# PEER expert layer: ordering on the vector engine while per-token one-hot gate matrices are built in groups

A Trainium2 kernel in raw Bass, reviewed for correctness before it was run.

## The reference

~~~python
import math
import jax, jax.numpy as jnp
from jax import lax
import numpy as np
D_MODEL = 1024
BATCH = 1
SEQ = 512
DEPTH = 2
N_MEM = 256
D_MIX = D_MODEL
D_RWKV = D_MIX // 2
RW_HEAD = 64
RW_HEADS = D_RWKV // RW_HEAD
RW_W_RANK = 64
RW_A_RANK = 64
RW_G_RANK = 128
RW_V_RANK = 32
RW_SPLITS = [D_RWKV, 2 * D_RWKV, 3 * D_RWKV, 3 * D_RWKV + RW_W_RANK, 3 * D_RWKV + RW_W_RANK + RW_A_RANK]
RW_COLS = 3 * D_RWKV + RW_W_RANK + RW_A_RANK + RW_G_RANK
D_S5 = D_MIX - D_RWKV
S5_CH = 16
S5_GROUPS = D_S5 // S5_CH
S5_STATE = 64
D_IN = RW_COLS + D_S5
XA_HEADS = 4
XA_HEAD = D_MODEL // XA_HEADS
PEER_HEADS = 8
PEER_NKEYS = 128
PEER_N = PEER_NKEYS * PEER_NKEYS
PEER_DQ = 256
PEER_DHALF = PEER_DQ // 2
PEER_TOPK = 16
PEER_BLOCK = 128
RMS_EPS = 1e-6
GN_EPS = 64e-5
kernel_name = 'hybrid_rwkv7_s5_peer_memxattn'
def rmsnorm(x, g):
    xf = x.astype(jnp.float32)
    y = xf * lax.rsqrt(jnp.mean(xf * xf, axis=-1, keepdims=True) + RMS_EPS)
    return (y * g.astype(jnp.float32)).astype(x.dtype)
def token_shift(z):
    return jnp.pad(z[:, :-1], ((0, 0), (1, 0), (0, 0)))
def rwkv7_recurrence(r, decay, k, v, a_vec, b_vec):
    bsz, _, nh, n = r.shape
    def step(state, inp):
        r_t, w_t, k_t, v_t, a_t, b_t = inp
        sa = jnp.einsum('bhij,bhj->bhi', state, a_t)
        state = (state * w_t[:, :, None, :] + sa[..., :, None] * b_t[..., None, :]
                 + v_t[..., :, None] * k_t[..., None, :])
        return state, jnp.einsum('bhij,bhj->bhi', state, r_t)
    xs = tuple(jnp.swapaxes(t, 0, 1) for t in (r, decay, k, v, a_vec, b_vec))
    s0 = jnp.zeros((bsz, nh, n, n), jnp.float32)
    _, y = lax.scan(step, s0, xs)
    return jnp.swapaxes(y, 0, 1)
def rwkv7_mix(z, h, mu, w0, w2, a0, a2, g2, k_k, k_a, r_k, lnx_g, lnx_b, v_first, vres):
    f32 = jnp.float32
    bsz, s, _ = z.shape
    z = z + (token_shift(z) - z) * mu
    r, k, v, wd, ad, gd = jnp.split(z, RW_SPLITS, axis=-1)
    w = -jax.nn.softplus(-(w0 + jnp.tanh(wd) @ w2)) - 0.5
    decay = jnp.exp(-jnp.exp(w.astype(f32)))
    if vres is None:
        v_first = v
    else:
        v0, v1, v2 = vres
        v = v + (v_first - v) * jax.nn.sigmoid(v0 + (h @ v1) @ v2)
    a = jax.nn.sigmoid(a0 + ad @ a2)
    g = jax.nn.sigmoid(gd) @ g2
    def heads(t):
        return t.reshape(bsz, s, RW_HEADS, RW_HEAD).astype(f32)
    kk = heads(k * k_k)
    kk = kk / jnp.maximum(jnp.sqrt(jnp.sum(kk * kk, axis=-1, keepdims=True)), 1e-12)
    k = k * (1.0 + (a - 1.0) * k_a)
    rh, kh, vh, ah = heads(r), heads(k), heads(v), heads(a)
    y = rwkv7_recurrence(rh, heads(decay), kh, vh, -kk, kk * ah)
    mean = jnp.mean(y, axis=-1, keepdims=True)
    var = jnp.mean(jnp.square(y - mean), axis=-1, keepdims=True)
    y = ((y - mean) * lax.rsqrt(var + GN_EPS)).reshape(bsz, s, D_RWKV)
    y = y * lnx_g.astype(f32) + lnx_b.astype(f32)
    bonus = jnp.sum(rh * kh * r_k.astype(f32), axis=-1, keepdims=True) * vh
    out = (y + bonus.reshape(bsz, s, D_RWKV)) * g.astype(f32)
    return out.astype(z.dtype), v_first
def complex_affine_combine(e1, e2):
    a1r, a1i, b1r, b1i = e1
    a2r, a2i, b2r, b2i = e2
    ar = a2r * a1r - a2i * a1i
    ai = a2r * a1i + a2i * a1r
    wr, wi = a2r[:, None], a2i[:, None]
    br = wr * b1r - wi * b1i + b2r
    bi = wr * b1i + wi * b1r + b2i
    return ar, ai, br, bi
def s5_mix(u, a_re, a_im, log_dt, b_re, b_im, c_re, c_im, d_skip, glu_w, glu_b, out_g):
    f32 = jnp.float32
    bsz, s, _ = u.shape
    uf = u.astype(f32).reshape(bsz, s, S5_GROUPS, S5_CH)
    lam_re = jnp.minimum(a_re.astype(f32), -1e-4)
    lam_im = a_im.astype(f32)
    dt = jnp.exp(log_dt.astype(f32))[:, None]
    mag = jnp.exp(lam_re * dt)
    lb_re = mag * jnp.cos(lam_im * dt)
    lb_im = mag * jnp.sin(lam_im * dt)
    den = lam_re * lam_re + lam_im * lam_im
    c1_re = ((lb_re - 1.0) * lam_re + lb_im * lam_im) / den
    c1_im = (lb_im * lam_re - (lb_re - 1.0) * lam_im) / den
    br, bi = b_re.astype(f32), b_im.astype(f32)
    bb_re = c1_re[..., None] * br - c1_im[..., None] * bi
    bb_im = c1_re[..., None] * bi + c1_im[..., None] * br
    bu_re = jnp.einsum('bsgc,gpc->sbgp', uf, bb_re)
    bu_im = jnp.einsum('bsgc,gpc->sbgp', uf, bb_im)
    ar_seq = jnp.broadcast_to(lb_re, (s, S5_GROUPS, S5_STATE))
    ai_seq = jnp.broadcast_to(lb_im, (s, S5_GROUPS, S5_STATE))
    _, _, x_re, x_im = lax.associative_scan(complex_affine_combine, (ar_seq, ai_seq, bu_re, bu_im), axis=0)
    y = (jnp.einsum('sbgp,gcp->bsgc', x_re, c_re.astype(f32))
         - jnp.einsum('sbgp,gcp->bsgc', x_im, c_im.astype(f32)))
    y = y.reshape(bsz, s, D_S5) + d_skip.astype(f32) * uf.reshape(bsz, s, D_S5)
    y = jax.nn.gelu(y)
    y = y * jax.nn.sigmoid(y @ glu_w.astype(f32) + glu_b.astype(f32))
    return rmsnorm(y, out_g).astype(u.dtype)
def mem_cross_attention(h, m, wq, wk, wv, wo):
    bsz, s, _ = h.shape
    q = (h @ wq).reshape(bsz, s, XA_HEADS, XA_HEAD)
    k = (m @ wk).reshape(bsz, N_MEM, XA_HEADS, XA_HEAD)
    v = (m @ wv).reshape(bsz, N_MEM, XA_HEADS, XA_HEAD)
    sc = jnp.einsum('bshd,bmhd->bhsm', q, k).astype(jnp.float32) * (XA_HEAD ** -0.5)
    p = jax.nn.softmax(sc, axis=-1).astype(v.dtype)
    o = jnp.einsum('bhsm,bmhd->bshd', p, v).reshape(bsz, s, D_MODEL)
    return o @ wo
def peer_ffn(h, wq, keys, u_tab, v_tab):
    bsz, s, d = h.shape
    hb = h.reshape(-1, PEER_BLOCK, d)
    def block(hc):
        q = (hc @ wq).reshape(PEER_BLOCK, PEER_HEADS, 2, PEER_DHALF)
        sc = jnp.einsum('thcd,hckd->thck', q, keys).astype(jnp.float32)
        s1, i1 = lax.top_k(sc[:, :, 0], PEER_TOPK)
        s2, i2 = lax.top_k(sc[:, :, 1], PEER_TOPK)
        cand = (s1[..., :, None] + s2[..., None, :]).reshape(PEER_BLOCK, PEER_HEADS, PEER_TOPK * PEER_TOPK)
        cidx = (i1[..., :, None] * PEER_NKEYS + i2[..., None, :]).reshape(PEER_BLOCK, PEER_HEADS, PEER_TOPK * PEER_TOPK)
        top, pos = lax.top_k(cand, PEER_TOPK)
        eidx = jnp.take_along_axis(cidx, pos, axis=-1)
        gate = jax.nn.softmax(top, axis=-1)
        ue = jnp.take(u_tab, eidx, axis=0)
        act = jax.nn.gelu(jnp.einsum('thkd,td->thk', ue, hc).astype(jnp.float32))
        ve = jnp.take(v_tab, eidx, axis=0)
        return jnp.einsum('thk,thkd->td', (gate * act).astype(ve.dtype), ve)
    return lax.map(block, hb).reshape(bsz, s, d)
def setup_inputs(seed: int = 0) -> dict:
    key = jax.random.key(seed)
    ks = iter(jax.random.split(key, 48))
    L = DEPTH
    LV = max(DEPTH - 1, 0)
    f32 = jnp.float32
    def nrm(shape, scale):
        return scale * jax.random.normal(next(ks), shape, f32)
    def gain(shape):
        return 1.0 + nrm(shape, 0.02)
    def unif(shape, lo, hi):
        return jax.random.uniform(next(ks), shape, f32, lo, hi)
    n_idx = jnp.arange(S5_STATE, dtype=f32)
    return {
        'x': nrm((BATCH, SEQ, D_MODEL), 1.0),
        'mem': nrm((BATCH, N_MEM, D_MODEL), 1.0),
        'norm_mix': gain((L, D_MODEL)),
        'w_in': nrm((L, D_MODEL, D_IN), D_MODEL ** -0.5),
        'rw_mu': unif((L, RW_COLS), 0.0, 1.0),
        'rw_w0': unif((L, D_RWKV), -6.0, -1.0),
        'rw_w2': nrm((L, RW_W_RANK, D_RWKV), 0.3 * RW_W_RANK ** -0.5),
        'rw_a0': nrm((L, D_RWKV), 0.3),
        'rw_a2': nrm((L, RW_A_RANK, D_RWKV), 0.3 * RW_A_RANK ** -0.5),
        'rw_g2': nrm((L, RW_G_RANK, D_RWKV), RW_G_RANK ** -0.5),
        'rw_kk': 0.85 + nrm((L, D_RWKV), 0.02),
        'rw_ka': gain((L, D_RWKV)),
        'rw_rk': nrm((L, RW_HEADS, RW_HEAD), 0.1),
        'rw_v0': 1.0 + nrm((LV, D_RWKV), 0.1),
        'rw_v1': nrm((LV, D_MODEL, RW_V_RANK), D_MODEL ** -0.5),
        'rw_v2': nrm((LV, RW_V_RANK, D_RWKV), 0.3 * RW_V_RANK ** -0.5),
        'rw_lnx_g': gain((L, D_RWKV)),
        'rw_lnx_b': nrm((L, D_RWKV), 0.01),
        's5_a_re': -0.5 + nrm((L, S5_GROUPS, S5_STATE), 0.01),
        's5_a_im': math.pi * n_idx + nrm((L, S5_GROUPS, S5_STATE), 0.01),
        's5_log_dt': unif((L, S5_GROUPS), math.log(1e-3), math.log(1e-1)),
        's5_b_re': nrm((L, S5_GROUPS, S5_STATE, S5_CH), (2 * S5_CH) ** -0.5),
        's5_b_im': nrm((L, S5_GROUPS, S5_STATE, S5_CH), (2 * S5_CH) ** -0.5),
        's5_c_re': nrm((L, S5_GROUPS, S5_CH, S5_STATE), S5_STATE ** -0.5),
        's5_c_im': nrm((L, S5_GROUPS, S5_CH, S5_STATE), S5_STATE ** -0.5),
        's5_d': nrm((L, D_S5), 1.0),
        's5_glu_w': nrm((L, D_S5, D_S5), D_S5 ** -0.5),
        's5_glu_b': nrm((L, D_S5), 0.01),
        's5_out_g': gain((L, D_S5)),
        'w_out': nrm((L, D_MIX, D_MODEL), D_MIX ** -0.5),
        'norm_xa': gain((L, D_MODEL)),
        'norm_mem': gain((L, D_MODEL)),
        'xa_wq': nrm((L, D_MODEL, D_MODEL), D_MODEL ** -0.5),
        'xa_wk': nrm((L, D_MODEL, D_MODEL), D_MODEL ** -0.5),
        'xa_wv': nrm((L, D_MODEL, D_MODEL), D_MODEL ** -0.5),
        'xa_wo': nrm((L, D_MODEL, D_MODEL), D_MODEL ** -0.5),
        'norm_ffn': gain((L, D_MODEL)),
        'peer_wq': nrm((L, D_MODEL, PEER_HEADS * PEER_DQ), D_MODEL ** -0.5),
        'peer_keys': nrm((L, PEER_HEADS, 2, PEER_NKEYS, PEER_DHALF), PEER_DHALF ** -0.5),
        'peer_u': nrm((L, PEER_N, D_MODEL), D_MODEL ** -0.5),
        'peer_v': nrm((L, PEER_N, D_MODEL), PEER_HEADS ** -0.5),
        'norm_final': gain((D_MODEL,)),
    }
def reference(x, mem, norm_mix, w_in, rw_mu, rw_w0, rw_w2, rw_a0, rw_a2, rw_g2, rw_kk, rw_ka, rw_rk,
              rw_v0, rw_v1, rw_v2, rw_lnx_g, rw_lnx_b, s5_a_re, s5_a_im, s5_log_dt, s5_b_re, s5_b_im,
              s5_c_re, s5_c_im, s5_d, s5_glu_w, s5_glu_b, s5_out_g, w_out, norm_xa, norm_mem,
              xa_wq, xa_wk, xa_wv, xa_wo, norm_ffn, peer_wq, peer_keys, peer_u, peer_v, norm_final):
    v_first = None
    for l in range(DEPTH):
        h = rmsnorm(x, norm_mix[l])
        z = h @ w_in[l]
        z_rw, u_s5 = z[..., :RW_COLS], z[..., RW_COLS:]
        vres = None if l == 0 else (rw_v0[l - 1], rw_v1[l - 1], rw_v2[l - 1])
        y_rw, v_first = rwkv7_mix(z_rw, h, rw_mu[l], rw_w0[l], rw_w2[l], rw_a0[l], rw_a2[l], rw_g2[l],
                                  rw_kk[l], rw_ka[l], rw_rk[l], rw_lnx_g[l], rw_lnx_b[l], v_first, vres)
        y_s5 = s5_mix(u_s5, s5_a_re[l], s5_a_im[l], s5_log_dt[l], s5_b_re[l], s5_b_im[l],
                      s5_c_re[l], s5_c_im[l], s5_d[l], s5_glu_w[l], s5_glu_b[l], s5_out_g[l])
        x = x + jnp.concatenate([y_rw, y_s5], axis=-1) @ w_out[l]
        x = x + mem_cross_attention(rmsnorm(x, norm_xa[l]), rmsnorm(mem, norm_mem[l]),
                                    xa_wq[l], xa_wk[l], xa_wv[l], xa_wo[l])
        x = x + peer_ffn(rmsnorm(x, norm_ffn[l]), peer_wq[l], peer_keys[l], peer_u[l], peer_v[l])
    return rmsnorm(x, norm_final)
_drawn_inputs = setup_inputs
def setup_inputs(seed=0):
    import zlib
    import numpy as np
    out = dict(_drawn_inputs(seed))
    spreads = {}
    factors = {'rw_w2': 3.166,
     'rw_kk': 3.061,
     'rw_v0': 17.189,
     'rw_lnx_g': 2.769,
     'rw_lnx_b': 3.934,
     's5_a_re': 63.824,
     's5_glu_b': 4.47,
     'norm_xa': 4.951,
     'norm_mem': 4.515,
     'norm_final': 8.409,
     'rw_v1': 5.934,
     'rw_v2': 5.876,
     'norm_ffn': 2.792}
    for name, (base, spread) in spreads.items():
        noise = np.random.default_rng([zlib.crc32(name.encode()), seed]).standard_normal(out[name].shape)
        drawn = base * np.exp(spread * noise) if base else spread * noise
        out[name] = __import__('jax').numpy.asarray(drawn.astype(out[name].dtype))
    for name, factor in factors.items():
        out[name] = (out[name] * factor).astype(out[name].dtype)
    return out
~~~

## The kernel before

This version failed with a data race:

~~~text
RaceCondition: Single-core race (core 0)
WRITE(same_248) without proper synchronization with prior op READ(same_248) which is DVE instruction #1732, but this WRITE is only synchronized with DVE instructions through #1728.
Prior Instruction I-18502 : DVE TensorTensor out=[dt.bfloat16@onehot_gates1_250_set+4096:[[6144, 128], [1, 2048]]] in=[dt.bfloat16@same_248_set:[[2048, 128], [1, 2048]], dt.bfloat16@gate_parts_215_set+1040:[[1536, 128], [0, 128], [1, 16]]] op=AluOpType.mult  update:S[onehots_made]++1
Current Instruction I-18506 : DVE TensorTensor wait:S[gates_spread]>=4 out=[dt.bfloat16@same_248_set:[[2048, 128], [1, 2048]]] in=[dt.bfloat16@ramps_245_set:[[2048, 128], [1, 2048]], dt.bfloat16@route_214_set+544:[[1024, 128], [0, 128], [1, 16]]] op=AluOpType.is_equal  update:S[vec_step]++1
~~~

Parts that the change does not touch are left out, as marked.

~~~python
import math
from contextlib import ExitStack
import concourse.bass as bass
from concourse import mybir
F32 = mybir.dt.float32
BF16 = mybir.dt.bfloat16
F32R = mybir.dt.float32r
ALU = mybir.AluOpType
ACT = mybir.ActivationFunctionType
AX = mybir.AxisListType
P = 128
D = 1024
KD = D // P
T = 512
DEPTH = 2
N_MEM = 256
D_HALF = 512
KH = D_HALF // P
RW_TILES = 14
IN_TILES = 18
HEADS, HEAD = 8, 64
CH = 64
NCH = T // CH
TB = T // P
S5_PAIRS = 16
S5_C = 16
SC = 8
SN = T // SC
XA_HEADS, XA_HEAD = 4, 256
PH, NKEY, TOPK = 8, 128, 16
HALF_KEYS = NKEY // 2
RMS_EPS, GN_EPS = 1e-6, 64e-5
DECAY_SCALE = -math.exp(-0.5)
TWO_PI_HI, TWO_PI_LO = 6.28125, 2 * math.pi - 6.28125
PI_IN = 3.1415925
ROUND = 12582912.0
LOWEST = -3.0e38
VEC = {}
# ... lines 39 to 44 left out
NVEC = _at
FREEING = [f"{n}{b}" for b in range(2) for n in (
# ... lines 47 to 54 left out
class Program:
# ... lines 56 to 59 left out
    def counts(self, name):
        if name not in self.known:
            self.known[name] = Signal(self.ctx.enter_context(self.nc.semaphore(name)))
            self.known[name].base = int(name in FREEING)
        return self.known[name]
    def sbuf(self, name, shape, dt):
        self.made += 1
        return self.nc.sbuf_tensor(f"{name}_{self.made}", shape, dt)
    def psum(self, name, shape, dt):
        self.made += 1
        return self.nc.psum_tensor(f"{name}_{self.made}", shape, dt)
# ... lines 71 to 471 left out
LEVELS = 5
TOK, GRAM, LOW = 1, 2, 3
INNER = lambda level: 2 + 2 * level
OUTER = lambda level: 3 + 2 * level
AKV, XZ, RQ, Y, FH = 14, 15, 16, 17, 18
BATCHES = 18
V_GRAM, V_LOW = 1, 2
V_INNER = lambda level: 1 + 2 * level
V_OUTER = lambda level: 2 + 2 * level
V_RQ, V_F = 13, 14
V_BATCHES = 14
A_TOK, A_AKV, A_XZ, A_Y, A_H = 1, 2, 3, 4, 5
A_BATCHES = 5
# ... lines 485 to 1234 left out
NRAW, NSPLIT, NPS = 3, 3, 2
UPS_HEAD, UPS_BRIDGE = 8, 6
GROUP = 16
GROUPS = T // GROUP
SPILL = 32
SLAB = 16
SLABS = NKEY // SLAB
GBANKS = 6
QTILES = 2 * PH
UPS_GROUP = lambda g: 1 + g % 2
# ... lines 1245 to 1254 left out
STREAM = stream_order()
UPS = len(STREAM)
BRIDGE = 2 + (PH - 1) * (UPS_HEAD + 2) + UPS_HEAD
GROUP_AT = [BRIDGE + UPS_BRIDGE + sum(UPS_GROUP(i) for i in range(g)) for g in range(GROUPS + 1)]
# ... lines 1259 to 1283 left out
def peer_experts(pg, layer, h_high, h_low):
# ... lines 1285 to 1294 left out
    flipped, flip_taken = pg.counts("route_flipped"), pg.counts("route_flip_taken")
    onehots_made, spread, gates_taken = pg.counts("onehots_made"), pg.counts("gates_spread"), pg.counts("gates_taken")
    weighed, added, ramps_made = pg.counts("up_weighed"), pg.counts("down_added"), pg.counts("ramps_made")
    vec_step = pg.counts("vec_step")
    queries, tables = pg.dram["peer_wq"][layer], (pg.dram["peer_u"][layer], pg.dram["peer_v"][layer])
    acts, gates = pg.dram["acts"], pg.dram["gates"]
    with ExitStack() as ctx:
# ... lines 1302 to 1389 left out
        def _(pe):
# ... lines 1391 to 1397 left out
                                   (h_high[:, k, :], h_low[:, k, :]), k == 0, k == KD - 1)
                last.then_inc(summed.sem, 1)
            def score(hd):
                pe.wait_ge(taken.sem, taken.at(STREAM.index(("q", 2 * hd + 1)) + 1))
                if hd >= 2:
                    pe.wait_ge(score_taken.sem, score_taken.at(2 * (hd - 1)))
                for tb in range(TB):
                    for x in range(2):
                        last = pe.matmul(sps[hd % 2][tb // 2][:, tb % 2, x, :], q[:, hd % 2, x, tb * P:(tb + 1) * P],
                                         keys[:, 2 * hd + x, :], start=True, stop=True)
                last.then_inc(scored.sem, 1)
            def spread_gates(g):
                pe.wait_ge(onehots_made.sem, onehots_made.at(g + 1))
                for c in range(GROUP // 4):
                    n = g * (GROUP // 4) + c
                    if n >= GBANKS:
                        pe.wait_ge(gates_taken.sem, gates_taken.at(n - GBANKS + 1))
                    for t in range(4):
                        for j in range(3):
                            last = pe.matmul(ps[2 + n % GBANKS][:, t * NKEY:(t + 1) * NKEY], one[g % 2][:, :, 4 * c + t],
                                             two[g % 2][:, j, :, 4 * c + t], start=(j == 0), stop=(j == 2))
                    last.then_inc(spread.sem, 1)
            pe.wait_ge(keys_loaded.sem, keys_loaded.at(16))
            tile(0)
            tile(1)
            m = 2
            for hd in range(PH):
                if hd == 0:
                    score(0)
                n = UPS_HEAD + 2 * (hd + 1 < PH)
                for i in range(n):
                    tile(m + i)
                    if i == 3 and hd + 1 < PH:
                        score(hd + 1)
                m += n
            for i in range(UPS_BRIDGE):
                tile(BRIDGE + i)
                if i == 2:
                    pe.wait_ge(found.sem, found.at(1))
                    for tb in range(TB):
                        bank = ps[2 + tb][:, :].rearrange("p (j n) -> p j n", n=P)
                        for j in range(3):
                            last = pe.transpose(bank[:, j, :], chosen[:, tb, j, :], pg.c["ident"][:, :])
                        last.then_inc(flipped.sem, 1)
            for g in range(GROUPS):
                for m in range(GROUP_AT[g], GROUP_AT[g + 1]):
                    tile(m)
                spread_gates(g)
            for m in range(GROUP_AT[GROUPS], UPS):
                tile(m)
            for e in range(NKEY):
                m = UPS + e
                pe.wait_ge(low_made.sem, low_made.at(m + 1))
                if e == 0:
                    pe.wait_ge(gates_taken.sem, gates_taken.at(T // 4))
                    pe.wait_ge(taken.sem, taken.at(UPS))
                for k in range(KD):
                    w = slice(k * P, (k + 1) * P)
                    last = product(pe, ps[k][:, :], (wh[m % NSPLIT][:, w], wl[m % NSPLIT][:, w]),
                                   (gh[m % NSPLIT][:, :], gl[m % NSPLIT][:, :]), e == 0, e == NKEY - 1)
                last.then_inc(summed.sem, 1)
        @block.scalar
        def _(act):
            def high(m):
                act.wait_ge(loaded[m % NRAW].sem, loaded[m % NRAW].at(16 * (m // NRAW + 1)))
                if m >= NSPLIT:
                    act.wait_ge(summed.sem, summed.at(m - NSPLIT + 1))
                if m >= UPS:
                    act.wait_ge(weighed.sem, weighed.at(m - UPS + 1))
                    split_high(act, gh[m % NSPLIT][:, :], mixed[m % 2][:, :])
                split_high(act, wh[m % NSPLIT][:, :], raw[m % NRAW][:, :]).then_inc(high_made.sem, 1)
            def take(m):
                kind, i = STREAM[m]
                act.wait_ge(summed.sem, summed.at(m + 1))
                if kind == "q":
                    hd, x = i // 2, i % 2
                    if hd >= 2:
                        act.wait_ge(scored.sem, scored.at(hd - 1))
                    act.activation(q[:, hd % 2, x, :], ps[m % NPS][:, :], ACT.Copy).then_inc(taken.sem, 1)
                else:
                    if i >= 2:
                        act.wait_ge(act_stored[i % 2].sem, act_stored[i % 2].at(16 * (i // 2)))
                    act.activation(up[i % 2][:, :], ps[m % NPS][:, :], ACT.Gelu_apprx_tanh).then_inc(taken.sem, 1)
            def step(m):
                take(m)
                if m + NSPLIT < UPS:
                    high(m + NSPLIT)
            def take_scores(hd):
                act.wait_ge(scored.sem, scored.at(hd + 1))
                if hd >= 2:
                    act.wait_ge(searched.sem, searched.at(hd - 1))
                for x in range(2):
                    act.activation(sc[:, hd % 2, 2 * x:2 * x + 2, :, :], sps[hd % 2][x], ACT.Copy).then_inc(score_taken.sem, 1)
            def take_gates(g):
                for c in range(GROUP // 4):
                    n = g * (GROUP // 4) + c
                    act.wait_ge(spread.sem, spread.at(n + 1))
                    tg = n // 8
                    if n % 8 == 0 and tg >= 2:
                        act.wait_ge(gates_stored[tg % 2].sem, gates_stored[tg % 2].at(16 * (tg // 2)))
                    act.activation(spill[tg % 2][:, :, 4 * (n % 8):4 * (n % 8) + 4],
                                   ps[2 + n % GBANKS][:, :].rearrange("p (t k) -> p k t", k=NKEY), ACT.Copy) \
                        .then_inc(gates_taken.sem, 1)
            for m in range(NSPLIT):
                high(m)
            step(0)
            step(1)
            m = 2
            for hd in range(PH):
                if hd == 0:
                    take_scores(0)
                n = UPS_HEAD + 2 * (hd + 1 < PH)
                for i in range(n):
                    step(m + i)
                    if i == 3 and hd + 1 < PH:
                        take_scores(hd + 1)
                m += n
            for i in range(UPS_BRIDGE):
                step(BRIDGE + i)
                if i == 0:
                    act.wait_ge(shifted.sem, shifted.at(1))
                    act.activation(best[:, :, :], best[:, :, :], ACT.Exp).then_inc(exped.sem, 1)
                if i == 2:
                    for tb in range(TB):
                        act.wait_ge(flipped.sem, flipped.at(tb + 1))
                        bank = ps[2 + tb][:, :].rearrange("p (j n) -> p j n", n=P)
                        act.activation(route[:, :, tb * P:(tb + 1) * P], bank[:, 0:2, :], ACT.Copy)
                        act.activation(gate[:, tb * P:(tb + 1) * P], bank[:, 2, :], ACT.Copy).then_inc(flip_taken.sem, 1)
            for g in range(GROUPS):
                for m in range(GROUP_AT[g], GROUP_AT[g + 1]):
                    step(m)
                take_gates(g)
            for m in range(GROUP_AT[GROUPS], UPS):
                step(m)
            for m in range(UPS, UPS + NKEY):
                high(m)
        @block.vector
        def _(dve):
            link = linker(dve, vec_step)
            done = [0]
            def lows(n):
                for m in range(done[0], min(done[0] + n, UPS)):
                    dve.wait_ge(high_made.sem, high_made.at(m + 1))
                    split_low(dve, wl[m % NSPLIT][:, :], raw[m % NRAW][:, :], wh[m % NSPLIT][:, :]).then_inc(low_made.sem, 1)
                    done[0] = m + 1
            def top16(some):
                for x, r, v, a in some:
                    last = dve.max(v[:, 0:8], x)
                link(last)
                for x, r, v, a in some:
                    dve.max_index(a[:, 0:8], v[:, 0:8], x)
                    last = dve.match_replace(out=r, in_to_replace=v[:, 0:8], in_values=x, imm_value=LOWEST)
                link(last)
                lows(1)
                for x, r, v, a in some:
                    last = dve.max(v[:, 8:16], r)
                link(last)
                for x, r, v, a in some:
                    last = dve.max_index(a[:, 8:16], v[:, 8:16], r)
                link(last)
            down = lambda x: x.rearrange("p (k a) -> p k a", a=1).to_broadcast([P, TOPK, TOPK])
            across = lambda x: x.rearrange("p (a k) -> p a k", a=1).to_broadcast([P, TOPK, TOPK])
            ramp = across(pg.c["ramp"][:, 0:TOPK])
            def search(hd):
                own = slice(hd * TOPK, (hd + 1) * TOPK)
                dve.wait_ge(score_taken.sem, score_taken.at(2 * hd + 2))
                for two_tb in range(2):
                    top16([(sc[:, hd % 2, tb, x, :], rest[:, tb, x * NKEY:(x + 1) * NKEY], top[:, tb, x, :], at[:, tb, x, :])
                           for tb in (2 * two_tb, 2 * two_tb + 1) for x in range(2)])
                    lows(1)
                dve.sem_inc(searched.sem, 1)
                dve.tensor_copy(atf[:, :, :, :], at[:, :, :, :])
                for tb in range(TB):
                    last = dve.tensor_tensor(cand[:, tb, :, :], down(top[:, tb, 0, :]), across(top[:, tb, 1, :]), ALU.add)
                link(last)
                lows(1)
                top16([(cand[:, tb, :, :].rearrange("p a b -> p (a b)"), rest[:, tb, :], best[:, tb, own], pos[:, tb, :])
                       for tb in range(TB)])
                lows(1)
                dve.tensor_scalar(spot[0][:, :, :], pos[:, :, :], 4, None, ALU.logical_shift_right)
                link(dve.tensor_scalar(spot[1][:, :, :], pos[:, :, :], TOPK - 1, None, ALU.bitwise_and))
                for j in range(2):
                    last = dve.tensor_copy(spotf[j][:, :, :], spot[j][:, :, :])
                link(last)
                for j in range(2):
                    for tb in range(TB):
                        last = dve.tensor_tensor(hit[j][:, tb, :, :], down(spotf[j][:, tb, :]), ramp, ALU.is_equal)
                link(last)
                lows(1)
                for j in range(2):
                    for tb in range(TB):
                        last = dve.tensor_tensor(hit[j][:, tb, :, :], hit[j][:, tb, :, :], across(atf[:, tb, j, :]), ALU.mult)
                link(last)
                lows(1)
                for j in range(2):
                    last = dve.reduce_sum(chosen[:, :, j, own], hit[j][:, :, :, :], AX.X)
                link(last)
                lows(1)
            def make_onehots(g):
                t = slice(g * GROUP, (g + 1) * GROUP)
                if g >= 2:
                    dve.wait_ge(spread.sem, spread.at((g - 1) * (GROUP // 4)))
                s = dve.tensor_tensor(same[:, :, :], ramps[:, :, :], route[:, 1:2, t].to_broadcast([P, NKEY, GROUP]), ALU.is_equal)
                link(s)
                dve.tensor_tensor(one[g % 2][:, :, :], ramps[:, :, :], route[:, 0:1, t].to_broadcast([P, NKEY, GROUP]), ALU.is_equal)
                for j in range(3):
                    last = dve.tensor_tensor(two[g % 2][:, j, :, :], same[:, :, :],
                                             parts[:, j:j + 1, t].to_broadcast([P, NKEY, GROUP]), ALU.mult)
                last.then_inc(onehots_made.sem, 1)
            lows(NSPLIT)
            for hd in range(PH):
                search(hd)
                lows(BRIDGE + 1 - (PH - 1 - hd) * (UPS_HEAD + 2) - done[0])
            heads = best[:, :, :].rearrange("p t (h k) -> p (t h) k", k=TOPK)
            link(dve.tensor_copy(total[:, :, :], heads[:, :, 0:1]))
            link(dve.tensor_tensor(heads, heads, total[:, :, :].to_broadcast([P, TB * PH, TOPK]), ALU.subtract))
            dve.sem_inc(shifted.sem, 1)
            lows(2)
            dve.wait_ge(exped.sem, exped.at(1))
            link(dve.reduce_sum(total[:, :, :].rearrange("p h a -> p (h a)"), heads, AX.X))
            link(dve.reciprocal(total[:, :, :], total[:, :, :]))
            for tb in range(TB):
                last = dve.tensor_tensor(chosen[:, tb, 2, :].rearrange("p (h k) -> p h k", k=TOPK), heads[:, tb * PH:(tb + 1) * PH, :],
                                         total[:, tb * PH:(tb + 1) * PH, :].to_broadcast([P, PH, TOPK]), ALU.mult)
            last.then_inc(found.sem, 1)
            lows(1)
            dve.wait_ge(flip_taken.sem, flip_taken.at(TB))
            for j in range(3):
                link(dve.tensor_copy(parts[:, j, :], gate[:, :]))
                if j < 2:
                    link(dve.tensor_tensor(gate[:, :], gate[:, :], parts[:, j, :], ALU.subtract))
            lows(2)
            dve.wait_ge(ramps_made.sem, ramps_made.at(1))
            for g in range(GROUPS):
                lows(UPS_GROUP(g))
                make_onehots(g)
            lows(UPS)
            def weigh(e):
                s = e // SLAB
                dve.wait_ge(act_loaded[e % 2].sem, act_loaded[e % 2].at(16 * (e // 2 + 1)))
                dve.wait_ge(slab_loaded[s % 2].sem, slab_loaded[s % 2].at(16 * (s // 2 + 1)))
                by = lambda x: x.rearrange("p (g t) -> p g t", t=SPILL)
                dve.tensor_tensor(by(mixed[e % 2][:, :]), by(acts_in[e % 2][:, :]),
                                  slabs[s % 2][:, :, (e % SLAB) * SPILL:(e % SLAB + 1) * SPILL], ALU.mult).then_inc(weighed.sem, 1)
            weigh(0)
            for e in range(NKEY):
                m = UPS + e
                if e + 1 < NKEY:
                    if e:
                        dve.wait_ge(high_made.sem, high_made.at(m))
                    weigh(e + 1)
                dve.wait_ge(high_made.sem, high_made.at(m + 1))
                split_low(dve, gl[m % NSPLIT][:, :], mixed[e % 2][:, :], gh[m % NSPLIT][:, :])
                split_low(dve, wl[m % NSPLIT][:, :], raw[m % NRAW][:, :], wh[m % NSPLIT][:, :]).then_inc(low_made.sem, 1)
            dve.wait_ge(summed.sem, summed.at(UPS + NKEY))
            for k in range(KD):
                last = dve.tensor_tensor(pg.xT[:, k, :], pg.xT[:, k, :], ps[k][:, :], ALU.add)
            last.then_inc(added.sem, 1)
            dve.wait_ge(added.sem, added.at(1))
    for m in range(UPS + NKEY):
        loaded[m % NRAW].passed(16)
    for s, n in ((high_made, UPS + NKEY), (low_made, UPS + NKEY), (summed, UPS + NKEY), (taken, UPS), (keys_loaded, 16),
                 (scored, PH), (score_taken, 2 * PH), (searched, PH), (shifted, 1), (exped, 1), (found, 1), (flipped, TB),
                 (flip_taken, TB), (onehots_made, GROUPS), (spread, T // 4), (gates_taken, T // 4), (weighed, NKEY),
                 (added, 1), (ramps_made, 1)):
        s.passed(n)
    for b in range(2):
        for s in (act_stored[b], act_loaded[b]):
            s.passed(16 * NKEY // 2)
        gates_stored[b].passed(16 * T // SPILL // 2)
        slab_loaded[b].passed(16 * SLABS // 2)
def build(nc, dram, out):
    with ExitStack() as ctx:
        def keep(name, shape, dt=F32):
            return ctx.enter_context(nc.sbuf_tensor(name, shape, dt))
        pg = Program(nc, ctx, dram)
        pg.xT = keep("xT", [P, KD, T])
        pg.vec = keep("vec", [P, NVEC])
        pg.v_first = keep("v_first", [P, KH, T])
        for name, shape in (("ones", [P, P]), ("ident", [P, P]), ("head_ones", [P, P]), ("gram_mask", [P, 4, P]),
                            ("lower_mask", [P, P]), ("level_mask", [P, 6, P]), ("level0_lower", [P, P]),
                            ("chunk_keep", [P, T]), ("ramp", [P, NKEY])):
            pg.c[name] = keep(name, shape)
        constants(pg)
        for layer in range(DEPTH):
            load_vectors(pg, layer)
            mixer(pg, layer)
            cross_attention(pg, layer)
            peer(pg, layer)
        with ExitStack() as own:
            yT = own.enter_context(pg.sbuf("yT", [P, KD, T], F32))
            norm(pg, pg.xT, vec(pg, "norm_final"), yT, T)
            stored = pg.counts("out_stored")
            with nc.Block() as block:
                @block.sync
                def _(sp):
                    sp.dma_start(out, yT[:, :, :]).then_inc(stored.sem, 16)
                    sp.wait_ge(stored.sem, stored.at(16))
def kernel(**inputs):
    import numpy as np
    import concourse.bacc as bacc
    from concourse.bass_utils import run_bass_kernel_spmd
    a = {k: np.asarray(v) for k, v in inputs.items()}
    L = DEPTH
    def tiles(w):
        n, k, m = w.shape
        return w.reshape(n, k // P, P, m // P, P).transpose(0, 3, 2, 1, 4).reshape(n, m // P, P, k)
    def rows(w):
        s = w.shape
        w = w.reshape(*s[:-2], s[-2] // P, P, s[-1])
        return np.moveaxis(w, -2, -3)
    def columns(v):
        return v.reshape(v.shape[0], -1, P).transpose(0, 2, 1)
    per_layer = {
        "norm_mix": a["norm_mix"], "norm_xa": a["norm_xa"], "norm_mem": a["norm_mem"], "norm_ffn": a["norm_ffn"],
        "norm_final": np.broadcast_to(a["norm_final"], (L, D)), "mu": a["rw_mu"], "w0": a["rw_w0"], "a0": a["rw_a0"],
        "kk": a["rw_kk"], "ka": a["rw_ka"], "rk": a["rw_rk"].reshape(L, D_HALF),
        "v0": a["rw_v0"][[max(l - 1, 0) for l in range(L)]], "lnx_g": a["rw_lnx_g"], "lnx_b": a["rw_lnx_b"],
        "s5_d": a["s5_d"], "glu_b": a["s5_glu_b"], "out_g": a["s5_out_g"],
    }
    pairs = lambda v: v.reshape(L, S5_PAIRS, P).transpose(0, 2, 1)
    def experts(w):
        return w.reshape(L, NKEY, NKEY, D).transpose(0, 2, 1, 3)
    arrays = {
        "xT": rows(a["x"][0].T), "memT": rows(a["mem"][0].T),
        "vec": np.concatenate([columns(per_layer[n]) for n in VEC], axis=2),
        "w_in": tiles(a["w_in"]), "w2": a["rw_w2"], "a2": a["rw_a2"], "g2": a["rw_g2"],
        "v1": rows(a["rw_v1"]), "v2": a["rw_v2"],
        "s5_are": pairs(a["s5_a_re"]), "s5_aim": pairs(a["s5_a_im"]),
        "s5_dt": pairs(np.repeat(a["s5_log_dt"], 64, axis=1).reshape(L, 32, 64)),
        "s5_bre": a["s5_b_re"], "s5_bim": a["s5_b_im"],
        "s5_cre": a["s5_c_re"].transpose(0, 1, 3, 2), "s5_cim": a["s5_c_im"].transpose(0, 1, 3, 2),
        "glu_w": tiles(a["s5_glu_w"]), "w_out": tiles(a["w_out"]),
        "xa_wq": tiles(a["xa_wq"]), "xa_wk": tiles(a["xa_wk"]), "xa_wo": tiles(a["xa_wo"]),
        "xa_wv": rows(a["xa_wv"]),
        "peer_wq": tiles(a["peer_wq"]),
        "peer_keys": a["peer_keys"].reshape(L, 2 * PH, NKEY, P).transpose(0, 3, 1, 2),
        "peer_u": experts(a["peer_u"]).reshape(L, NKEY, NKEY, KD, P).transpose(0, 1, 4, 3, 2).reshape(L, NKEY, P, D),
        "peer_v": experts(a["peer_v"]),
    }
    nc = bacc.Bacc("TRN2", target_bir_lowering=False, num_devices=1)
    dram, sent = {}, {}
    for name, v in arrays.items():
        v = np.ascontiguousarray(v)
        sent[f"in_{name}"] = v
        dram[name] = nc.dram_tensor(f"in_{name}", v.shape, mybir.dt.from_np(v.dtype), kind="ExternalInput").ap()
    out = nc.dram_tensor("out", (P, KD, T), F32, kind="ExternalOutput").ap()
    dram["acts"] = nc.dram_tensor("acts", (NKEY, P, T), F32, kind="Internal").ap()
    dram["gates"] = nc.dram_tensor("gates", (T // SPILL, P, NKEY, SPILL), F32, kind="Internal").ap()
    build(nc, dram, out)
    r = run_bass_kernel_spmd(nc, [sent], core_ids=[0])
    y = r.results[0]["out"]
    return y.transpose(1, 0, 2).reshape(D, T).T.reshape(1, T, D)
~~~

## The change

The expert block turns each token's chosen key pairs and softmax gates into one-hot matrices on VectorE. TensorE multiplies these into a dense gate table, which is later multiplied into the up-projection activations. The scratch tile `same` is rewritten for every group of 16 tokens, and the previous group's three products must have finished reading it. The change makes VectorE wait on its own `onehots_made` count before starting the next group, so the rewrite follows the last read.

~~~diff
--- before.py
+++ after.py
@@ -1594,8 +1594,10 @@
                 link(last)
                 lows(1)
             def make_onehots(g):
                 t = slice(g * GROUP, (g + 1) * GROUP)
+                if g >= 1:
+                    dve.wait_ge(onehots_made.sem, onehots_made.at(g))
                 if g >= 2:
                     dve.wait_ge(spread.sem, spread.at((g - 1) * (GROUP // 4)))
                 s = dve.tensor_tensor(same[:, :, :], ramps[:, :, :], route[:, 1:2, t].to_broadcast([P, NKEY, GROUP]), ALU.is_equal)
                 link(s)
~~~

## The check

The check is the build for the chip, then a run in the instruction-level simulator with its race detector on. The run must end, and the outputs must be finite and agree with the reference within bounds. The ways it can end:

A. it passes
B. a data race: two accesses to the same memory (SBUF, PSUM or DRAM) that nothing orders, a PSUM bank conflict among them
C. a semaphore race: a wait that different increments can meet, or an increment or clear that is not ordered with a wait and can change what the wait sees
D. deadlock or hang: instructions wait on each other for ever, whether the build finds the cycle, the simulator stops, or the run times out
E. NaN or inf turns up in an output or on the way
F. wrong values: finite, but they differ from the reference by more than the check allows
G. a read of memory that was never written or still holds another tile's data, or an access out of bounds
H. the build refuses the kernel: no space, an operand or instruction that the hardware rules do not allow, or a check of the builder such as low-precision accumulation
I. the chip stops the program with an error

## The review, before the run

**The reported race.** `same` is written by the first `is_equal` of group g and read by three multiplies, the last of which carries `last.then_inc(onehots_made.sem, 1)`. The new `dve.wait_ge(onehots_made.sem, onehots_made.at(g))` needs g increments, and groups 0 to g-1 give exactly g. It therefore covers all three reads, and the earlier failure at g = 2 is closed.

**Why g = 1 did not fail before.** The searches leave 83 lows done, and lows 2, 1 and 2 make 88, while `GROUP_AT[0]` is 86. VectorE thus runs two lows ahead.
- Before g = 1 its last low needs a `summed` from group 1's first tile, which follows `spread_gates(0)` and so `onehots_made` 1.
- Before g = 2 the chain stops one tile short.
- - So for `same` the detector credits only the semaphore chain, and program order on VectorE gives no credit.

**Deadlock and semaphores.** The new wait is on increments already issued by the same engine, so it adds no cycle. Only VectorE increments `onehots_made`. The count is 16 per layer, matching `(onehots_made, GROUPS)` in the `passed` list.

**Other buffers of the group loop.**
- `one` and `two` alternate by g % 2. `spread.at((g - 1) * (GROUP // 4))` covers TensorE's reads of group g-2. Safe.
- `same` write to read is ordered by `link(s)`. `parts` and `gate` are linked step by step. Safe.
- PSUM banks 2 to 7 are reused after `gates_taken.at(n - GBANKS + 1)`. The four three-term sums in a bank run one after another, so `start` never cuts an open sum. Safe.
- `spill` waits on `gates_stored`. The down phase waits for `gates_taken.at(T // 4)` and `taken.at(UPS)` before taking all eight banks. Safe.

**The down phase, which the failed run never reached.** VectorE's order is W0, W1, G0, L0, W2, G1, L1, W3 and so on. W is `weigh`, G is the `split_low` that reads `mixed`, and L is the `split_low` of the weights.
- `weigh(e + 1)` overwrites `mixed[(e + 1) % 2]`, which is the buffer G(e-1) read two instructions earlier.
- The guard is `dve.wait_ge(high_made.sem, high_made.at(m))`. That value was already awaited before G(e-1), so it adds nothing. It proves that ScalarE finished reading `mixed` for e-1. Through `weighed.at(m - UPS + 1)` it reaches back on VectorE only to W(e-1).
- G(e-1) comes after W(e), so this chain does not cover it. `low_made`, which L(e-1) raises, is not awaited here.
- The other waits are `act_loaded` and `slab_loaded`. If the activation load waits for `weighed` to free its buffer, it also reaches only W(e-1).
- A raw load m+1 freed by the low of m-2 reaches only L(e-2). Only an unseen loader that issues activation e+1 after raw load m+2 would cover G(e-1).

With numbers, at e = 1 `weigh(2)` writes `mixed[0]`. G0 read it, L0 lies between, and VectorE is known complete only through W0. This is the same shape as the reported race: a read, one low, then a write. The Trainium skill's Vector engine page also says the pipeline drain is not a data-visibility fence on one engine.

The write-to-read side of `mixed` is sound: H(e), ScalarE's `high` for chunk e, waits for W(e), and G(e) waits for H(e). `gh`, `gl`, `wh` and `wl` are three deep and freed through `summed`. 144 is even, so `mixed[m % 2]` and `mixed[e % 2]` agree.

**Layout and numerics.** `one` selects the first key on partitions and `two` the second on columns, and `experts` transposes the tables to match. Three bf16 parts carry essentially all the bits of an fp32 gate. Near ties in top-k leave a small risk.

**Least trusted place.** `weigh(e + 1)` against the preceding `split_low(dve, gl[...], mixed[...])`. The hidden load blocks are the only thing that could order them.

A 28%, B 60%, C 2%, D 3%, E 1%, F 4%, G 1%, H 1%, I 0%.

Forecast: B.

## The result

The version failed with a data race.

~~~text
RaceCondition: Single-core race (core 0)
WRITE(weighed0_219) without proper synchronization with prior op READ(weighed0_219) which is DVE instruction #1938, but this WRITE is only synchronized with DVE instructions through #1936.
Prior Instruction I-18857 : DVE TensorTensor wait:S[tile_high_made]>=145 out=[dt.float32r@gate_low0_224_set:[[512, 128], [1, 512]]] in=[dt.float32@weighed0_219_set:[[512, 128], [1, 512]], dt.float32@gate_high0_221_set:[[512, 128], [1, 512]]] op=AluOpType.subtract 
Current Instruction I-18862 : DVE TensorTensor wait:S[gates_loaded0]>=16 out=[dt.float32@weighed0_219_set:[[512, 128], [1, 512]]] in=[dt.float32@act_in0_217_set:[[512, 128], [1, 512]], dt.float32@gates_in0_253_set+64:[[8192, 128], [512, 16], [1, 32]]] op=AluOpType.mult  update:S[up_weighed]++1
~~~

## The repair

A later version passed the same check. Against the failing version:

~~~diff
--- before.py
+++ after.py
@@ -1641,18 +1641,19 @@
                 by = lambda x: x.rearrange("p (g t) -> p g t", t=SPILL)
                 dve.tensor_tensor(by(mixed[e % 2][:, :]), by(acts_in[e % 2][:, :]),
                                   slabs[s % 2][:, :, (e % SLAB) * SPILL:(e % SLAB + 1) * SPILL], ALU.mult).then_inc(weighed.sem, 1)
             weigh(0)
             for e in range(NKEY):
                 m = UPS + e
                 if e + 1 < NKEY:
                     if e:
                         dve.wait_ge(high_made.sem, high_made.at(m))
+                        dve.wait_ge(low_made.sem, low_made.at(m))
                     weigh(e + 1)
                 dve.wait_ge(high_made.sem, high_made.at(m + 1))
                 split_low(dve, gl[m % NSPLIT][:, :], mixed[e % 2][:, :], gh[m % NSPLIT][:, :])
                 split_low(dve, wl[m % NSPLIT][:, :], raw[m % NRAW][:, :], wh[m % NSPLIT][:, :]).then_inc(low_made.sem, 1)
             dve.wait_ge(summed.sem, summed.at(UPS + NKEY))
             for k in range(KD):
                 last = dve.tensor_tensor(pg.xT[:, k, :], pg.xT[:, k, :], ps[k][:, :], ALU.add)
             last.then_inc(added.sem, 1)
             dve.wait_ge(added.sem, added.at(1))
~~~

## Why

**Which trips.** The prior instruction waits for `tile_high_made` to reach 145 and reads `weighed0`. That is `dve.wait_ge(high_made.sem, high_made.at(m + 1))` with m = 144. UPS is 144 if the stream holds the 16 query tiles and 128 up tiles, so this is e = 0 and the instruction is `split_low(dve, gl[m % NSPLIT][:, :], mixed[e % 2][:, :], gh[m % NSPLIT][:, :])`.

The current instruction reads `gates_in0` at offset 64, which is (e % SLAB) * SPILL with e % 16 = 2 and SPILL = 32. It waits for `gates_loaded0` at 16, which belongs to slab 0. So it is `weigh(2)`, issued in trip e = 1. The small absolute counts place both in layer 0, provided these signals start from zero there.

**The order of events.** Call `weigh(e)` W, the split that reads `mixed` G, and the weight split L. VectorE's code order is W0, W1, G0, L0, W2. W2 rewrites `mixed[0]`, which G0 read.

Apart from the two load waits inside `weigh`, trip 1 has one guard before W2: `dve.wait_ge(high_made.sem, high_made.at(m))`, a wait for 145 again. ScalarE raises that count after `act.wait_ge(weighed.sem, weighed.at(m - UPS + 1))`, which is a wait for W0's increment. The chain from W2 back to VectorE is therefore high_made 145, then ScalarE's split for e = 0, then W0. G0 stands two places later.

The numbers agree. If only compute instructions are counted, W0, W1 and G0 are #1936, #1937 and #1938, and the tool says "only synchronized with DVE instructions through #1936". The earlier report fits the same counting: five compute instructions from `same`'s write (#1728) to its last read (#1732).

G carries no increment of its own. The first increment after it in the queue is L's `low_made`, which VectorE did not await in this loop. The load waits evidently reach no later than #1936 either, since the tool found nothing closer.

**The repair.** One line does it: `dve.wait_ge(low_made.sem, low_made.at(m))`. In trip e the count m = UPS + e is reached by the increment of L(e-1). L(e-1) follows G(e-1) in the queue, so W(e+1) now comes after the read of the buffer it rewrites. At e = 1 that is 145, raised by L0.

The line cures the ordering and does not merely hide the report. It cannot deadlock, because the increment belongs to an instruction already issued on the same engine. It sits under `if e:` because `weigh(1)` is the first write to `mixed[1]` in the layer. The existing `high_made` wait is still about ScalarE's read of `mixed`.

**The change under review** is not the cause. With it, the tool no longer reports `same`, and the run got on to the down phase. It removed one fault and let the next, of the same shape, come to light.

**Not settled.** The hidden load blocks, and what the linker emits, are known only through the tool's counts.

## On a chip

Harm on a chip is not shown, and the checker's objection may be all there is. The overwrite follows an earlier read on the same engine, whose queue the Trainium skill's TensorE page gives as strict FIFO, and L0 stands between the two. The skill's VectorE page measures stale data for a read after a write without a semaphore, and finds that one intervening instruction removes it; it gives no measurement of a write after a read.

## The review in hindsight

The review was right, and the deciding step was to follow the guard before `weigh(e + 1)` back to the VectorE instruction it proves complete: "Through `weighed.at(m - UPS + 1)` it reaches back on VectorE only to W(e-1)." It then worked e = 1 with numbers and named `weigh(2)`, `mixed[0]`, G0 and W0, all of which the tool's message bears out. It also noticed that `low_made` was not awaited there, which is the semaphore the repair uses.

It held back some probability because the load blocks are left out above. That was fair, and the message shows that they give no closer order.

One real slip: "The count is 16 per layer, matching `(onehots_made, GROUPS)`". GROUPS is T // GROUP = 512 // 16 = 32, so the count is 32. The match with the `passed` list still holds, so the conclusion was not affected.

## What to carry to other kernels

When a race report is fixed on one scratch tile, look for the same shape in the code the run had not yet reached: a buffer read and later rewritten by one engine with no semaphore between. For each rewrite, follow every wait back to the last instruction of the writing engine that it proves complete, and compare that with the last reader. About the writing engine, a wait on another engine's progress proves only what that other engine had itself waited for, directly or through further waits. If the reader has no increment, on VectorE, whose queue is strict FIFO, a later compute instruction's increment can be awaited, as the repair does with `low_made`. This does not carry over to DMA queues, where a later DMA's count need not prove an earlier DMA complete.
